# A change to a kernel

A Trainium2 kernel in raw Bass. Each change is traced through the code before it is run; then its result is given, and at the end why.

## The inputs

From the reference program:

~~~python
D_MODEL = 1024
BATCH = 1
SEQ = 1024
DEPTH = 1
DEC_BATCH = 8
DEC_SEQ = 16
PAST_LEN = 512
CHUNK = 64
Q_BLOCK = 128
EPS = 1e-6
D_FF = 2816
MLA_HEADS = 8
Q_LORA = 384
KV_LORA = 256
NOPE_DIM = 64
ROPE_DIM = 32
MLA_V_DIM = 64
ROPE_THETA = 10000.0
FOX_HEADS = 8
FOX_HEAD_DIM = 64
FOX_W = FOX_HEADS * FOX_HEAD_DIM
MIX_W = MLA_HEADS * MLA_V_DIM + FOX_W
IN_COLS = Q_LORA + KV_LORA + ROPE_DIM + 3 * FOX_W + FOX_HEADS
kernel_name = "mla_fox_macaron_streaming_step"
_drawn_inputs = setup_inputs
def setup_inputs(seed: int = 0) -> dict:
    key = jax.random.key(seed)
    ks = jax.random.split(key, 32)
    f32 = jnp.float32
    def nrm(k, shape, scale=1.0):
        return jax.random.normal(k, shape, f32) * scale
    def gain(k, n):
        return 1.0 + 0.02 * jax.random.normal(k, (DEPTH, n), f32)
    return {
        "x_prompt": nrm(ks[0], (BATCH, SEQ, D_MODEL)),
        "x_sample": nrm(ks[1], (DEC_BATCH, DEC_SEQ, D_MODEL)),
        "cache_mla_ckv": nrm(ks[2], (DEPTH, DEC_BATCH, PAST_LEN, KV_LORA)),
        "cache_mla_krope": nrm(ks[3], (DEPTH, DEC_BATCH, PAST_LEN, ROPE_DIM)),
        "cache_fox_k": nrm(ks[4], (DEPTH, DEC_BATCH, PAST_LEN, FOX_HEADS, FOX_HEAD_DIM)),
        "cache_fox_v": nrm(ks[5], (DEPTH, DEC_BATCH, PAST_LEN, FOX_HEADS, FOX_HEAD_DIM)),
        "cache_fox_logf": jax.nn.log_sigmoid(3.0 + nrm(ks[6], (DEPTH, DEC_BATCH, PAST_LEN, FOX_HEADS))),
        "g_ffn1_pre": gain(ks[7], D_MODEL),
        "g_ffn1_post": gain(ks[8], D_MODEL),
        "w_ffn1_gu": nrm(ks[9], (DEPTH, D_MODEL, 2 * D_FF), D_MODEL ** -0.5),
        "w_ffn1_down": nrm(ks[10], (DEPTH, D_FF, D_MODEL), D_FF ** -0.5),
        "g_mix_pre": gain(ks[11], D_MODEL),
        "g_mix_post": gain(ks[12], D_MODEL),
        "w_in": nrm(ks[13], (DEPTH, D_MODEL, IN_COLS), D_MODEL ** -0.5),
        "b_forget": 3.0 + 0.1 * nrm(ks[14], (DEPTH, FOX_HEADS)),
        "g_q_latent": gain(ks[15], Q_LORA),
        "w_q_up": nrm(ks[16], (DEPTH, Q_LORA, MLA_HEADS * (NOPE_DIM + ROPE_DIM)), Q_LORA ** -0.5),
        "g_kv_latent": gain(ks[17], KV_LORA),
        "w_kv_up": nrm(ks[18], (DEPTH, KV_LORA, MLA_HEADS * (NOPE_DIM + MLA_V_DIM)), KV_LORA ** -0.5),
        "w_out": nrm(ks[19], (DEPTH, MIX_W, D_MODEL), MIX_W ** -0.5),
        "g_ffn2_pre": gain(ks[20], D_MODEL),
        "g_ffn2_post": gain(ks[21], D_MODEL),
        "w_ffn2_gu": nrm(ks[22], (DEPTH, D_MODEL, 2 * D_FF), D_MODEL ** -0.5),
        "w_ffn2_down": nrm(ks[23], (DEPTH, D_FF, D_MODEL), D_FF ** -0.5),
    }
def setup_inputs(seed=0):
    import zlib
    import numpy as np
    out = dict(_drawn_inputs(seed))
    spreads = {}
    factors = {'g_ffn1_pre': 3.283,
     'g_ffn1_post': 4.945,
     'g_mix_post': 11.92,
     'g_q_latent': 8.0,
     'g_kv_latent': 3.02,
     'g_ffn2_pre': 21.505,
     'g_ffn2_post': 34.792,
     'cache_fox_logf': 4.089}
    for name, (base, spread) in spreads.items():
        noise = np.random.default_rng([zlib.crc32(name.encode()), seed]).standard_normal(out[name].shape)
        drawn = base * np.exp(spread * noise) if base else spread * noise
        out[name] = __import__('jax').numpy.asarray(drawn.astype(out[name].dtype))
    for name, factor in factors.items():
        out[name] = (out[name] * factor).astype(out[name].dtype)
    return out
~~~

## The kernel

This version passes the check below. Parts that the changes do not touch are left out, as marked.

~~~python
import numpy as np
import concourse.bass as bass
from concourse import mybir
from contextlib import ExitStack
F32, F32R, BF16 = mybir.dt.float32, mybir.dt.float32r, mybir.dt.bfloat16
ACT, ALU, AX = mybir.ActivationFunctionType, mybir.AluOpType, mybir.AxisListType
P = 128
D = 1024
KD = D // P
SEQ, DECB, DECT, PAST = 1024, 8, 16, 512
T = SEQ + DECB * DECT
TT = T // P
PT = SEQ // P
TG, GN = 3, T // 3
FF = 2816
FC = FF // P
FB = 2
NB = FC // FB
EPS = 1e-6
HALF = 512
# ... lines 21 to 29 left out
                def _(pool):
                    for s in self.sems:
                        pool.sem_clear(s)
# ... lines 33 to 37 left out
    def sem(self, name):
        self.sems.append(self.ctx.enter_context(self.nc.semaphore(f"{self.tag}_{name}")))
        return self.sems[-1]
    def block(self):
        return self.nc.Block()
def plain(ap):
    return ap.bitcast(F32)
def split_product(pe, out, w_hi, w_lo, x_hi, x_lo, first, last):
    pe.matmul(out, w_hi, x_hi, start=first, stop=False)
    pe.matmul(out, w_hi, x_lo, start=False, stop=False)
    return pe.matmul(out, w_lo, x_hi, start=False, stop=last)
class Region:
    def __init__(self, nc, tag, start, size):
        self.nc, self.tag, self.at, self.end = nc, tag, start, start + size
    def take(self, name, shape, dt=F32):
        size = int(np.prod(shape[1:])) * 4
        assert self.at + size <= self.end
        part = self.nc.alloc_sbuf_tensor_at(f"{self.tag}_{name}", shape, dt, offset=self.at)
        self.at += size
        return part
class Boundary:
    def __init__(self, k, name, acc, acc_ready, ident, xT_hi, xT_lo, post, pre, buffers, flips):
        self.acc, self.acc_ready, self.ident, self.xT_hi, self.xT_lo = acc, acc_ready, ident, xT_hi, xT_lo
        self.post, self.pre, self.flips = post, pre, flips
        self.gain, self.resid, self.normed_rows, self.junk = [
            [buffers[i].take(f"{name}_{what}{m}", [P, D])[:, :] for m in range(2)] for i, what in enumerate(("gain", "resid", "normed", "junk"))]
        self.lag = 2 if post else 0
        self.steps = TT + (self.lag + 2 if pre else 0)
# ... lines 66 to 81 stand in the diff
    def load_and_store(self, sp, end=TT, start=0):
# ... lines 83 to 90 stand in the diff
        for m, t in self.stages(s):
            if m == 1 and self.post:
                act.wait_ge(self.summed, t + 1)
            else:
                self.acc_ready(act, t)
            if t:
                act.wait_ge(self.squared[m], t)
            act.activation(self.junk[m], self.acc[:, t, :], ACT.Square, accum_out=self.ssq[:, m, t:t + 1]).then_inc(self.squared[m], 1)
# ... lines 99 to 102 left out
        if self.pre is not None and 0 <= t < TT:
            for h in range(2):
                act.wait_ge(self.flipped, 2 * t + h + 1)
                act.activation(self.xT_hi[:, 4 * h:4 * h + 4, t * P:t * P + P], self.flips[(2 * t + h) % 4].rearrange("p (k n) -> p k n", k=4),
                               ACT.Copy).then_inc(self.hi_ok, 1)
    def dve(self, dve, s):
# ... lines 109 to 113 left out
        if self.pre is not None and 0 <= t < TT:
            for h in range(2):
                cols = slice(t * P, t * P + P)
                dve.wait_ge(self.hi_ok, 2 * t + h + 1)
                dve.tensor_tensor(self.xT_lo[:, 4 * h:4 * h + 4, cols], self.flips[(2 * t + h) % 4].rearrange("p (k n) -> p k n", k=4),
                                  plain(self.xT_hi[:, 4 * h:4 * h + 4, cols]), ALU.subtract).then_inc(self.lo_ok, 1)
# ... lines 120 to 122 left out
        for m, t in self.stages(s):
            if t == 0:
                dve.wait_ge(self.gain_in[m], 16)
            if m and t >= 2:
                dve.wait_ge(self.flipped, 2 * (t - 2) + 2)
# ... lines 128 to 137 stand in the diff
            if t >= 2:
                pe.wait_ge(self.lo_ok, 2 * (t - 2) + h + 1)
            for c in range(4):
                kk = 4 * h + c
                last = pe.transpose(self.flips[(2 * t + h) % 4][:, c * P:c * P + P], self.normed_rows[t % 2][:, kk * P:kk * P + P], self.ident[:, :])
            last.then_inc(self.flipped, 1)
def gate_up_source(w_gu):
    return w_gu.rearrange("(k p) (s f n) -> p k s f n", p=P, s=2, n=P)
def load_gate_up(sp, raw, w_gu, at, loaded):
    for s in range(2):
        sp.dma_start(raw[:, :, s * P:s * P + P], gate_up_source(w_gu)[:, :, s, at, :].rearrange("p k f n -> p (k f) n")).then_inc(loaded, 16)
def feed_forward(nc, tag, ident, acc, xT_hi, xT_lo, w_gu, w_down, gu_raw, gu_in, rows_of, entry_pre, exit_post, exit_pre, load_next):
    with Tools(nc, tag) as k:
# ... lines 151 to 166 left out
        prod = k.sb("prod", [P, 2, GN])
# ... lines 168 to 172 left out
        hi_ok = k.sem("hi_ok")
        W = FB + 1
        lo_ok = k.sem("lo_ok")
        GU = FB * TG
        gu_ready = k.sem("gu_ready")
# ... lines 178 to 186 left out
        LAST = NB - 1
# ... lines 188 to 192 left out
        entry = Boundary(k, "entry", acc, row_there, ident, xT_hi, xT_lo, None, entry_pre,
                         borrowed("dn_hi", "dn_lo", "a_hi", "a_lo"),
                         [down_ps[:, n, :] for n in range(4)]) if rows_of else None
        leave = Boundary(k, "exit", acc, row_summed, ident, xT_hi, xT_lo, exit_post, exit_pre,
                         borrowed("gu_raw0", "gu_raw1", "gu_hi0", "gu_hi1"),
                         [gate_ps[:, 0, :], gate_ps[:, 1, :], up_ps[:, 0, :], up_ps[:, 1, :]])
        with k.block() as block:
            @block.sync
            def _(sp):
                def gate_up(i, ahead, j):
                    sp.wait_ge(lo_ok, i * W + (ahead * W + j + 1))
                    load_gate_up(sp, gu_raw[j], w_gu, bass.ds(i * FB + (ahead * FB + j), 1), gu_in[j])
                def down(i, ahead):
                    sp.wait_ge(lo_ok, i * W + (ahead * W + W))
                    sp.dma_start(dn_raw[:, :, :], dn_src[:, bass.ds(i * FB + ahead * FB, FB), :]).then_inc(dn_in, 16)
                if rows_of:
                    for t in range(TT):
# ... lines 210 to 225 stand in the diff
            def _(pool):
                def gate_up(i, ahead, j):
                    pool.wait_ge(hi_ok, i * W + (ahead * W + j + 1))
                    pool.tensor_tensor(gu_lo[j][:, :, :], gu_raw[j][:, :, :], plain(gu_hi[j][:, :, :]), ALU.subtract).then_inc(lo_ok, 1)
                def down(i):
                    pool.wait_ge(hi_ok, i * W + W)
                    pool.tensor_tensor(dn_lo[:, :, :], dn_raw[:, :, :], plain(dn_hi[:, :, :]), ALU.subtract).then_inc(lo_ok, 1)
                pool.sem_inc(lo_ok, W)
                for j in range(FB):
                    gate_up(0, 0, j)
                with pool.Fori(0, LAST) as i:
                    down(i)
                    for j in range(FB):
                        gate_up(i, 1, j)
                down(LAST)
# ... lines 241 to 243 left out
            def _(act):
                def gate_up(i, ahead, j):
                    act.wait_ge(gu_in[j], i * 32 + (ahead * 32 + 32))
                    act.wait_ge(gu_ready, i * GU + (ahead * GU + TG * (j + 1)))
                    act.activation(gu_hi[j][:, :, :], gu_raw[j][:, :, :], ACT.Copy).then_inc(hi_ok, 1)
                def units(i):
                    for j in range(FB):
                        for g in range(TG):
                            u = j * TG + g
                            act.wait_ge(gu_ready, i * GU + (GU + u + 1))
                            act.activation(silu[:, u % 2, :], gate_ps[:, u % 2, 0:GN], ACT.Silu).then_inc(silu_ok, 1)
                            act.wait_ge(prod_ok, i * GU + (2 + u + 1))
                            act.activation(a_hi[:, j, g * GN:g * GN + GN], prod[:, u % 2, :], ACT.Copy).then_inc(a_hi_ok, 1)
                        if j == 0:
                            act.wait_ge(dn_in, i * 16 + 16)
                            act.wait_ge(down_ready, i * DU + 1)
                            act.activation(dn_hi[:, :, :], dn_raw[:, :, :], ACT.Copy).then_inc(hi_ok, 1)
# ... lines 261 to 268 stand in the diff
                        gate_up(i, 1, j)
                units(LAST)
                for s in range(leave.steps):
                    leave.act(act, s)
            @block.vector
            def _(dve):
                def units(i):
                    for j in range(FB):
                        for g in range(TG):
                            u = j * TG + g
                            dve.wait_ge(silu_ok, i * GU + (u + 1))
                            dve.tensor_tensor(prod[:, u % 2, :], up_ps[:, u % 2, 0:GN], silu[:, u % 2, :], ALU.mult).then_inc(prod_ok, 1)
                            dve.wait_ge(a_hi_ok, i * GU + (u + 1))
                            dve.tensor_tensor(a_lo[:, j, g * GN:g * GN + GN], prod[:, u % 2, :], plain(a_hi[:, j, g * GN:g * GN + GN]),
                                              ALU.subtract).then_inc(a_lo_ok, 1)
# ... lines 284 to 294 left out
                for s in range(entry.steps if entry else 0):
                    entry.dve(dve, s)
# ... lines 297 to 299 left out
                with dve.Fori(1, LAST) as i:
# ... lines 301 to 303 left out
                units(LAST)
                for s in range(leave.steps + 1):
                    if s < TT:
                        down(LAST, s)
                    if s:
# ... lines 309 to 315 stand in the diff
                    pe.wait_ge(prod_ok, i * GU + (u + 1))
                    toks = slice(g * GN, g * GN + GN)
                    for s, bank in enumerate((gate_ps, up_ps)):
# ... lines 319 to 325 stand in the diff
                    pe.wait_ge(a_lo_ok, i * GU + ((FB - 1) * TG + t * P // GN + 1))
                    for h in range(2):
                        m = 2 * t + h
                        pe.wait_ge(added, i * DU + (m + 1))
                        for j in range(FB):
                            last = split_product(pe, down_ps[:, m % DR, :], a_hi[:, j, t * P:t * P + P], a_lo[:, j, t * P:t * P + P],
                                                 dn_hi[:, j, h * HALF:h * HALF + HALF], dn_lo[:, j, h * HALF:h * HALF + HALF], j == 0, j == FB - 1)
                        last.then_inc(down_ready, 1)
                def block_products(i, first=False):
# ... lines 335 to 344 stand in the diff
                for t in range(TT):
                    down(0, t)
                with pe.Fori(1, LAST) as i:
                    block_products(i)
                    for t in range(TT):
                        down(i, t)
                block_products(LAST)
                AFTER = 4
                for t in range(TT + AFTER):
                    if t < TT:
                        down(LAST, t)
                    if leave.pre is not None and t >= AFTER:
                        leave.pe(pe, t - AFTER)
QL, KVL, ROPE, NOPE, VD = 384, 256, 32, 64, 64
H = 8
FW = H * 64
QW = NOPE + ROPE
IN_COLS = QL + KVL + ROPE + 3 * FW + H
FOX_AT = QL + KVL + ROPE
GATE_AT = IN_COLS - H
QC, KC = QL // P, KVL // P
KH = KD // 2
def load_in_group(sp, raw, w_in, columns, loaded):
    src = w_in.rearrange("(k p) n -> p k n", p=P)
    for h in range(2):
        at = 0
        for c0, w in columns:
            sp.dma_start(raw[h][:, :, at:at + w], src[:, h * KH:h * KH + KH, c0:c0 + w]).then_inc(loaded[h], 16)
            at += w
def input_projection(nc, tag, w_in, raw, raw_at, first_in, xT_hi, xT_lo, fox_rows, cq, ckv, gate):
    cols = [[(FOX_AT + n * FW, FW)] for n in range(3)] + [[(0, QL), (GATE_AT, H)], [(QL, KVL + ROPE)]]
    width = [sum(w for _, w in c) for c in cols]
    NG = len(cols)
    R = 3
    with Tools(nc, tag) as k:
        stage = k.sb("stage", [P, R, HALF])
        k.sb("before_raw", [P, (raw_at - nc.sbuf_base) // 4])
        assert nc.sbuf_base == raw_at
        k.sb("raw_place", [P, 2 * KH * HALF])
        hi = [k.sb(f"hi{h}", [P, KH, HALF], F32R) for h in range(2)]
        lo = [k.sb(f"lo{h}", [P, KH, HALF], F32R) for h in range(2)]
        prod = k.ps("prod", [P, R, HALF])
# ... lines 387 to 393 stand in the diff
        with k.block() as block:
            @block.sync
# ... lines 396 to 402 stand in the diff
                            sp.wait_ge(taken, R + n * TT + t + 1)
                            sp.dma_start(fox_rows[n, t * P:t * P + P, :], stage[:, t % R, :]).then_inc(stored[t % R], 16)
                for s in range(R):
                    sp.wait_ge(stored[s], 3 * TT // R * 16)
# ... lines 407 to 431 stand in the diff
                                dve.wait_ge(stored[t % R], 16 * (n * TT // R + t // R))
                            dve.tensor_copy(stage[:, t % R, :], prod[:, t % R, :]).then_inc(taken, 1)
                        elif n == 3:
                            dve.tensor_copy(gate[:, t, :], prod[:, t % R, QL:QL + H])
                            dve.tensor_copy(cq[:, t, :], prod[:, t % R, 0:QL]).then_inc(taken, 1)
                        else:
                            dve.tensor_copy(ckv[:, t, :], prod[:, t % R, 0:KVL + ROPE]).then_inc(taken, 1)
            @block.tensor
            def _(pe):
# ... lines 441 to 455 stand in the diff
                for n in range(3, NG):
                    group(n, width[n])
def latents(nc, tag, ident, cq, ckv, gate, g_q, g_kv, b_forget, w_q_up, w_kv_up, cos_sin, q_rows, kv_rows, region, krope, logf, ckv_out, krope_out, logf_out):
    R = 3
    HQ = H * QW // 2
    with Tools(nc, tag) as k:
# ... lines 462 to 464 left out
        z, mag, e, lnp = [k.sb(n, [P, TT, H]) for n in ("z", "mag", "e", "lnp")]
# ... lines 466 to 474 left out
        prod = k.ps("prod", [P, 4, HALF])
        w_at = [k.sem(f"w_at{n}") for n in range(2)]
        consts_in, w_hi, w_q_lo, w_kv_lo, squared, mean_ok, root_ok, rstd_ok, normed, flipped, hi_ok, lo_ok, made, taken, rotated, roped = [
            k.sem(n) for n in ("consts_in", "w_hi", "w_q_lo", "w_kv_lo", "squared", "mean_ok", "root_ok", "rstd_ok", "normed", "flipped", "hi_ok", "lo_ok",
                               "made", "taken", "rotated", "roped")]
        zed, magged, exped, lned, gated, key_rotated, key_roped, stored = [
            k.sem(n) for n in ("zed", "magged", "exped", "lned", "gated", "key_rotated", "key_roped", "stored")]
# ... lines 482 to 485 left out
        with k.block() as block:
            @block.sync
            def _(sp):
                sp.dma_start(gq_bc[:, :], g_q.partition_broadcast(P)).then_inc(consts_in, 16)
                sp.dma_start(gkv_bc[:, :], g_kv.partition_broadcast(P)).then_inc(consts_in, 16)
                sp.dma_start(bf_bc[:, :], b_forget.partition_broadcast(P)).then_inc(consts_in, 16)
                sp.dma_start(cs[:, :, :, :], cos_sin).then_inc(consts_in, 16)
                sp.dma_start(q_raw[:, :, :], w_q_up.rearrange("(k p) n -> p k n", p=P)).then_inc(w_at[0], 16)
# ... lines 494 to 503 stand in the diff
                pool.wait_ge(w_hi, 1)
                pool.tensor_tensor(q_lo[:, :, :], q_raw[:, :, :], plain(q_hi[:, :, :]), ALU.subtract).then_inc(w_q_lo, 1)
            @block.scalar
            def _(act):
                def evacuate(t):
                    for h in range(2):
                        n = made_by(t - 1) + h
                        act.wait_ge(made, n + 1)
                        act.activation(q_rows[:, t, h * HQ:h * HQ + HQ], prod[:, n % 4, 0:HQ], ACT.Copy).then_inc(taken, 1)
                    for h in range(2 if t < PT else 0):
                        n = made_by(t - 1) + 2 + h
                        act.wait_ge(made, n + 1)
                        act.activation(kv_rows[:, t, h * HALF:h * HALF + HALF], prod[:, n % 4, :], ACT.Copy).then_inc(taken, 1)
                def split_high(t):
                    for m, (_, _, hi, _, pieces) in enumerate(both):
                        act.wait_ge(flipped, 2 * t + m + 1)
                        if t >= R:
                            act.wait_ge(made, made_by(t - R))
                        act.activation(hi[:, t % R, :, :], flip[:, (2 * t + m) % 4, 0:pieces * P].rearrange("p (k n) -> p k n", n=P), ACT.Copy).then_inc(hi_ok, 1)
                for t in range(TT + 2):
# ... lines 524 to 529 left out
                        act.activation(root[:, t, :], mean[:, t, :], ACT.Sqrt).then_inc(root_ok, 1)
                    for n, (raw, hi) in enumerate(((q_raw, q_hi), (kv_raw, kv_hi))):
                        if t == n:
                            act.wait_ge(w_at[n], 16)
                            act.activation(hi[:, :, :], raw[:, :, :], ACT.Copy).then_inc(w_hi, 1)
                    if 0 <= t - 1 < TT:
# ... lines 536 to 547 stand in the diff
                    for m, (_, _, hi, lo, pieces) in enumerate(both):
                        dve.wait_ge(hi_ok, 2 * t + m + 1)
                        dve.tensor_tensor(lo[:, t % R, :, :], flip[:, (2 * t + m) % 4, 0:pieces * P].rearrange("p (k n) -> p k n", n=P),
                                          plain(hi[:, t % R, :, :]), ALU.subtract).then_inc(lo_ok, 1)
                def rope(t):
                    dve.wait_ge(taken, made_by(t - 1) + 2)
# ... lines 554 to 559 left out
                    for n, (x, y) in enumerate(((q1, c), (q2, s), (q1, s), (q2, c))):
                        last = dve.tensor_tensor(rot[:, n, :, :], x, y, ALU.mult)
# ... lines 562 to 565 left out
                for t in range(TT + 2):
                    if t < TT:
# ... lines 568 to 575 left out
                        for m, (rows, w, _, _, _) in enumerate(both):
                            gain = (gq_bc, gkv_bc)[m]
                            dve.scalar_tensor_tensor(rows[:, t, 0:w], rows[:, t, 0:w], rstd[:, t, m:m + 1], gain[:, :], ALU.mult, ALU.mult).then_inc(normed, 1)
                    if t == 1:
                        dve.wait_ge(w_hi, 2)
                        dve.tensor_tensor(kv_lo[:, :, :], kv_raw[:, :, :], plain(kv_hi[:, :, :]), ALU.subtract).then_inc(w_kv_lo, 1)
                    if 0 <= t - 1 < TT:
                        split_low(t - 1)
                    if t == 2:
                        c, s = cs[:, :, 0, :], cs[:, :, 1, :]
                        dve.tensor_tensor(rot_k[:, :, 0, :], x1, c, ALU.mult)
                        dve.tensor_tensor(rot_k[:, :, 1, :], x2, s, ALU.mult)
                        dve.tensor_tensor(rot_k[:, :, 2, :], x1, s, ALU.mult)
                        dve.tensor_tensor(rot_k[:, :, 3, :], x2, c, ALU.mult).then_inc(key_rotated, 1)
                        dve.wait_ge(key_rotated, 1)
# ... lines 591 to 600 stand in the diff
                    for m, (rows, _, _, _, pieces) in enumerate(both):
                        pe.wait_ge(normed, 2 * t + m + 1)
                        if t >= 2:
                            pe.wait_ge(lo_ok, 2 * (t - 2) + m + 1)
                        for c in range(pieces):
                            last = pe.transpose(flip[:, (2 * t + m) % 4, c * P:c * P + P], rows[:, t, c * P:c * P + P], ident[:, :])
                        last.then_inc(flipped, 1)
                def up(t, m, w_hi_, w_lo_, width):
                    _, _, hi, lo, pieces = both[m]
                    pe.wait_ge(lo_ok, 2 * t + m + 1)
# ... lines 611 to 643 left out
def prompt_attention(nc, tag, ident, ident_bf, mask_bf, kdim, scale, loaded, load_count, stage_head, stage_ops, v_of, o_rows, o_at):
    with Tools(nc, tag) as k:
# ... lines 646 to 676 left out
        def prep_parts(b, r):
            st, hi, lo = (q_st, qT_hi, qT_lo) if r % 2 == 0 else (k_st, kT_hi, kT_lo)
            cols = slice(r // 2 * HALF, r // 2 * HALF + HALF)
            return st[b], hi[b][0:kdim, cols], lo[b][0:kdim, cols]
        with k.block() as block:
            @block.gpsimd
            def _(pool):
                for b in range(2):
                    pool.memset(nmax[b][:, :, :], 0.0).then_inc(cleared, 1)
                    pool.memset(v_st[b][:, :, VD:VD + 1], 1.0).then_inc(cleared, 1)
                if load_count:
                    pool.wait_ge(loaded, load_count * 16)
                with pool.Fori(0, PAIRS) as i:
                    for b in range(2):
                        pool.wait_ge(prepared, i * (2 * PREP) + (b + 1) * PREP)
                        stage_head(pool, i * 2 + b, q_st[b], k_st[b], staged)
                        pool.wait_ge(pv_ok, i * (2 * NCH) + (b + 1) * NCH)
                        pool.tensor_copy(v_st[b][:, :, 0:VD], v_of(i * 2 + b)).then_inc(v_staged, 1)
            @block.scalar
            def _(act):
# ... lines 697 to 701 left out
                def preparation(n, b, step):
                    for r in PREP_AT.get(step, ()):
                        _, hi, _ = prep_parts(b, r)
# ... lines 705 to 729 left out
            def _(dve):
                def preparation(n, b, step):
                    for r in PREP_AT.get(step, ()):
                        _, hi, lo = prep_parts(b, r)
# ... lines 734 to 739 left out
                    if step in ROWS_AT:
                        g = ROWS_AT[step]
                        cols = slice(g * HALF, g * HALF + HALF)
# ... lines 743 to 778 left out
            def _(pe):
# ... lines 780 to 785 left out
                def preparation(n, b, step):
# ... lines 787 to 794 left out
                    for t in MAX_AT.get(step, ()):
# ... lines 796 to 800 left out
                        cols = (t + 1) * P
# ... lines 802 to 865 left out
def fox_prompt(nc, ident, ident_bf, mask_bf, tri, ones, logf, rows, loaded, o_rows):
    scale = 64 ** -0.5
    with Tools(nc, "decay") as k:
        q_decay = k.sb("q_decay", [P, PT, H, 2])
        k_decay = k.sb("k_decay", [P, PT, H, 2])
        with Tools(nc, "cumsum") as c:
# ... lines 872 to 876 left out
            before = c.sb("before", [P, PT, H])
            summed, step = c.sem("summed"), c.sem("step")
            with k.block() as block:
                @block.tensor
                def _(pe):
                    every = logf[:, 0:PT, :]
                    pe.matmul(within[:, :, :], tri, every, start=True, stop=True)
                    pe.matmul(totals[:, :, :], ones, every, start=True, stop=True).then_inc(summed, 1)
# ... lines 885 to 932 left out
            def _(sp):
                sp.dma_start(logs_in[:, :, :, :], cache_logf.rearrange("b (p r) h -> p b r h", r=CK)).then_inc(rows_in, 16)
                tail = slice(SEQ, T)
                sp.dma_start(fq[:, :], fox_rows[0, tail, :]).then_inc(rows_in, 16)
                sp.dma_start(fk[:, :], fox_rows[1, tail, :]).then_inc(rows_in, 16)
                sp.dma_start(cn[:, :], ckv_out[tail, :]).then_inc(rows_in, 16)
                sp.dma_start(kn[:, :], krope_out[tail, :]).then_inc(rows_in, 16)
                sp.dma_start(s["w_kv"][:, :, :], w_kv_up.rearrange("(k p) n -> p k n", p=P)).then_inc(rows_in, 16)
                sp.dma_start(new_logs[:, :, :], logf_out[tail, :].rearrange("(b t) h -> t b h", t=NEW)).then_inc(rows_in, 16)
                sp.dma_start(sel_low, select).then_inc(sel_at, 16)
                sp.dma_start(sel_high, select).then_inc(sel_at, 16)
                sp.wait_ge(sel_at, 32)
            @block.gpsimd
            def _(pool):
                pool.memset(s["qbd"][:, :, :, :], 0.0).then_inc(ready, 1)
                pool.memset(ones[:, :], 1.0).then_inc(ready, 1)
# ... lines 949 to 1030 left out
def sample_attention(nc, ident, ident_bf, mask_bf, head_pick, s, cache_ckv, cache_krope, cache_fk, cache_fv, fox_rows, ckv_out, o_rows, prompt_rows, prompt_loaded):
    with Tools(nc, "dec") as k:
# ... lines 1033 to 1084 left out
        with k.block() as block:
            @block.sync
            def _(sp):
                with sp.Fori(0, DECB // 2) as i:
                    for b in range(2):
                        def cache_of(src):
                            return src[bass.ds(i * 2 + b, 1), :, :].rearrange("b (p r) n -> p (b r) n", r=CK)
                        sp.wait_ge(flip_ready, i * (2 * FLIPS) + (b + 1) * FLIPS)
                        sp.dma_start(kr[b][:, :, :], cache_of(cache_krope)).then_inc(keys_in[b], 16)
                        sp.dma_start(fk[b][:, :, :], cache_of(cache_fk)).then_inc(keys_in[b], 16)
                        sp.wait_ge(kept, i * 2 + (b + 1))
                        sp.dma_start(ckv_in[b][:, :, :], cache_of(cache_ckv)).then_inc(keys_in[b], 16)
                        sp.wait_ge(pv_ok, i * 4 + (2 * b + 2))
                        sp.dma_start(fv[b][:, :, :], cache_of(cache_fv)).then_inc(values_in[b], 16)
                        new = bass.ds((i * 2 + b) * NEW + SEQ, NEW)
                        sp.dma_start(cn[b][:, :], ckv_out[new, :]).then_inc(values_in[b], 16)
                        sp.dma_start(vn[b][:, :], fox_rows[2, new, :]).then_inc(values_in[b], 16)
            @block.gpsimd
            def _(pool):
                with pool.Fori(0, DECB // 2) as i:
                    for b in range(2):
                        n = i * 2 + b
                        pool.wait_ge(s_ready, i * 4 + (2 * b + 2))
                        pool.tensor_copy(qc[b][:, :, :].unsqueeze(2), s["qcT"][:, :, bass.ds(n, 1), :, :].rearrange("p c b h t -> p c b (h t)")).then_inc(staged, 1)
                        pool.tensor_copy(qr[b][:, :].unsqueeze(1), s["qrT"][:, bass.ds(n, 1), :, :].rearrange("p b h t -> p b (h t)")).then_inc(staged, 1)
                        pool.tensor_copy(qf[b][:, :, :].unsqueeze(2), s["qbd"][:, :, bass.ds(n, 1), :]).then_inc(staged, 1)
                        pool.tensor_copy(qa[b][:, :].unsqueeze(1), s["aug_l"][:, bass.ds(n, 1), :]).then_inc(staged, 1)
# ... lines 1112 to 1118 left out
            def _(act):
# ... lines 1120 to 1125 left out
                def exponents(i2, b):
                    act.wait_ge(max_ok, i2 * 4 + (2 * b + 2))
                    for m in range(2):
                        act.activation(p_sb[m][:, :], span[m], ACT.Exp, bias=nmax[:, b, m:m + 1],
                                       scale=QW ** -0.5 if m == 0 else 1.0, accum_out=total[:, b, m:m + 1]).then_inc(exp_ok, 1)
# ... lines 1131 to 1265 left out
                def _(sp):
                    load_fox_rows(sp, fox_rows, prompt_rows, prompt_loaded)
# ... lines 1268 to 1287 left out
                def _(dve):
                    for n, (b, m) in enumerate(units):
                        dve.wait_ge(hop, n + 1)
                        if m == 0:
                            dve.tensor_copy(olT[:, :, :, b, :], banks[m][:, 0:KVL].rearrange("p (c h t) -> p c h t", c=KC, t=NEW)).then_inc(hopped, 1)
                        else:
                            dve.tensor_copy(ofT[:, :, b, :], banks[m][0:64, 0:P].rearrange("p (h t) -> p h t", t=NEW)).then_inc(hopped, 1)
                    dve.wait_ge(hop, len(units) + 1)
                    dve.tensor_copy(o_rows[:, PT, 0:HALF], mla_out)
                    dve.tensor_copy(o_rows[:, PT, HALF:D], fox_out)
def output_projection(nc, tag, ident, w_out, xT_hi, xT_lo, acc, post, pre, load_next):
    RAW = 4
    with Tools(nc, tag) as k:
        hi = k.sb("hi", [P, KD, D], F32R)
        lo = k.sb("lo", [P, KD, D], F32R)
        raw_at = nc.sbuf_base
        raw = k.sb("raw", [P, RAW, D])
        more_at = nc.sbuf_base
        k.sb("more", [P, 4, D])
        prod = k.ps("prod", [P, 2, HALF])
        flip = k.ps("flip", [P, 2, HALF])
        leave_flip = k.ps("leave_flip", [P, 4, HALF])
        w_at = [k.sem(f"w_at{s}") for s in range(RAW)]
        w_lo = [k.sem(f"w_lo_{n}") for n in ("pool", "dve")]
        w_hi, flipped, hi_ok, lo_ok, made, taken = [k.sem(n) for n in ("w_hi", "flipped", "hi_ok", "lo_ok", "made", "taken")]
# ... lines 1313 to 1322 left out
        with k.block() as block:
            @block.sync
            def _(sp):
                for c in range(KD):
                    if c >= RAW:
                        sp.wait_ge(w_lo[c % 2], (c - RAW) // 2 + 1)
                    sp.dma_start(raw[:, c % RAW, :], src[:, c, :]).then_inc(w_at[c % RAW], 16)
                leave.load_first(sp)
                leave.load_and_store(sp, TT - 2)
                sp.wait_ge(made, 2 * TT)
                load_next(sp)
                leave.load_and_store(sp, TT, TT - 2)
# ... lines 1335 to 1351 left out
            def _(pool):
                for c in range(0, KD, 2):
                    split_weight(pool, c)
                for t in range(TT):
                    leave.pool(pool, t)
            @block.vector
            def _(dve):
                def split_low(t):
                    for h in range(2):
                        dve.wait_ge(hi_ok, 2 * t + h + 1)
                        dve.tensor_tensor(xT_lo[:, 4 * h:4 * h + 4, t * P:t * P + P], flip[:, h, :].rearrange("p (k n) -> p k n", k=4),
                                          plain(xT_hi[:, 4 * h:4 * h + 4, t * P:t * P + P]), ALU.subtract).then_inc(lo_ok, 1)
# ... lines 1364 to 1375 left out
            def _(pe):
                def turn(t):
                    for h in range(2):
                        if t:
                            pe.wait_ge(lo_ok, 2 * (t - 1) + h + 1)
                        for c in range(4):
                            kk = 4 * h + c
# ... lines 1383 to 1402 left out
def layer(nc, x_prompt, x_sample, cache_ckv, cache_krope, cache_fk, cache_fv, cache_logf, g1_pre, g1_post, w1_gu, w1_down,
# ... lines 1404 to 1411 left out
    with Tools(nc, "all") as k:
# ... lines 1413 to 1421 left out
                def _(sp):
                    sp.dma_start(ident[:, :], identity).then_inc(consts_in, 16)
                    sp.dma_start(wide[:, :], masks).then_inc(consts_in, 16)
                    sp.dma_start(tri[:, :], triangle).then_inc(consts_in, 16)
                    sp.dma_start(head_pick[:, :], pick).then_inc(consts_in, 16)
                @block.vector
                def _(dve):
                    dve.wait_ge(consts_in, 64)
                    dve.memset(ones[:, :], 1.0)
                    dve.tensor_copy(ident_bf[:, :], ident[:, :])
                    dve.tensor_copy(mask_bf[:, :], wide[:, :])
        acc = k.sb("acc", [P, TT, D])
        xT_at = nc.sbuf_base
        xT_hi, xT_lo = k.sb("xT_hi", [P, KD, T], F32R), k.sb("xT_lo", [P, KD, T], F32R)
# ... lines 1436 to 1451 left out
        with Tools(nc, "mix") as m:
            fox_loaded = m.sem("fox_loaded")
            logf, krope = m.sb("logf", [P, TT, H]), m.sb("krope", [P, TT, ROPE])
# ... lines 1455 to 1466 left out
                    def _(dve):
                        dve.tensor_copy(q_sample[:, :], q_rows[:, PT, :])
# ... lines 1469 to 1480 left out
def kernel(**inputs):
# ... lines 1482 to 1514 left out
    y, ckv, krope, fox, logf = (r[f"out_{n}"] for n in outs)
# ... lines 1516 to 1520 left out
~~~

## The check

Each version is built for the chip and then run in the instruction-level simulator with its race detector on. The run must end, and the outputs must be finite and agree with the reference within bounds. A version can fail by a data race, a semaphore race, a deadlock, NaN or inf, wrong values, a read of memory that it has not written, or a refusal by the build. The simulator fills memory that was never written with NaN and refuses most reads of bytes that still belong to an earlier tile. The race detector takes semaphore waits and drains, with what follows from them, as order. Queue order serves between TensorE's matmuls and transposes, except in the row-tile case below; on another engine it does not order a compute instruction's write after an earlier compute instruction's read, whatever the distance. It also counts as data races, when nothing orders them, two engines on one PSUM bank and 32-partition quadrant, reads included; two matmuls from different row tiles of one tiling mode into one bank and quadrant; and two Pool instructions in which different Q7 cores both read or both write the same 16 partitions, the cores being counted from each operand's start partition. A wait on an engine's compute instruction covers its earlier compute instructions. Most reads of SBUF or PSUM bytes last written under another tensor's name are refused, padding included.

## Change 1, to the kernel above

~~~diff
--- before.py
+++ after.py
@@ -66,16 +66,20 @@
         stats = k.sb(f"{name}_stats", [P, 4, 2, TT])
         self.ssq, self.mean, self.root, self.rstd = [stats[:, n, :, :] for n in range(4)]
         self.gain_in = [k.sem(f"{name}_gain_in{m}") for m in range(2)]
-        self.resid_in = [k.sem(f"{name}_resid_in{m}") for m in range(2)]
+        if pre is None:
+            self.resid, self.normed_rows = self.resid + self.normed_rows, None
+        self.ring = len(self.resid)
+        self.resid_in = [k.sem(f"{name}_resid_in{m}") for m in range(self.ring)]
         self.squared, self.mean_ok, self.root_ok, self.rstd_ok, self.normed = [
             [k.sem(f"{name}_{n}_{m}") for m in ("post", "pre")] for n in ("squared", "mean_ok", "root_ok", "rstd_ok", "normed")]
+        self.by_dve = 0 if pre is not None else 2
         self.summed, self.stored, self.flipped, self.hi_ok, self.lo_ok = [k.sem(f"{name}_{n}") for n in ("summed", "stored", "flipped", "hi_ok", "lo_ok")]
     def stages(self, s):
         return [(m, t) for m, t, on in ((0, s, self.post), (1, s - self.lag, self.pre)) if on and 0 <= t < TT]
     def load_first(self, sp):
         if self.post:
             sp.dma_start(self.gain[0], self.post[0].partition_broadcast(P)).then_inc(self.gain_in[0], 16)
-            for t in range(2):
+            for t in range(self.ring):
                 sp.dma_start(self.resid[t], self.post[2](t)).then_inc(self.resid_in[t], 16)
         if self.pre is not None:
             sp.dma_start(self.gain[1], self.pre.partition_broadcast(P)).then_inc(self.gain_in[1], 16)
@@ -83,8 +87,8 @@
         for t in range(start, end):
             sp.wait_ge(self.summed, t + 1)
             sp.dma_start(self.post[3](t), self.acc[:, t, :]).then_inc(self.stored, 16)
-            if t + 2 < TT:
-                sp.dma_start(self.resid[t % 2], self.post[2](t + 2)).then_inc(self.resid_in[t % 2], 16)
+            if t + self.ring < TT:
+                sp.dma_start(self.resid[t % self.ring], self.post[2](t + self.ring)).then_inc(self.resid_in[t % self.ring], 16)
         if end == TT:
             sp.wait_ge(self.stored, 16 * TT)
     def act(self, act, s):
@@ -128,10 +132,18 @@
             dve.wait_ge(self.rstd_ok[m], t + 1)
             dst = self.normed_rows[t % 2] if m else self.acc[:, t, :]
             dve.scalar_tensor_tensor(dst, self.acc[:, t, :], self.rstd[:, m, t:t + 1], self.gain[m], ALU.mult, ALU.mult).then_inc(self.normed[m], 1)
+        if s == TT - 1:
+            for t in range(TT - self.by_dve, TT):
+                self.add(dve, t)
+    def add(self, eng, t):
+        eng.wait_ge(self.normed[0], t + 1)
+        eng.wait_ge(self.resid_in[t % self.ring], 16 * (t // self.ring + 1))
+        if t == TT - self.by_dve:
+            eng.wait_ge(self.summed, t)
+        eng.tensor_tensor(self.acc[:, t, :], self.acc[:, t, :], self.resid[t % self.ring], ALU.add).then_inc(self.summed, 1)
     def pool(self, pool, t):
-        pool.wait_ge(self.normed[0], t + 1)
-        pool.wait_ge(self.resid_in[t % 2], 16 * (t // 2 + 1))
-        pool.tensor_tensor(self.acc[:, t, :], self.acc[:, t, :], self.resid[t % 2], ALU.add).then_inc(self.summed, 1)
+        if t < TT - self.by_dve:
+            self.add(pool, t)
     def pe(self, pe, t):
         pe.wait_ge(self.normed[1], t + 1)
         for h in range(2):
@@ -210,16 +222,15 @@
                         sp.dma_start(acc[:, t, :], rows_of(t)).then_inc(row_in[t], 16)
                         if t == 0:
                             entry.load_first(sp)
-                        if t in (1, 4):
-                            gate_up(0, 0, t // 3)
+                        if t in (2, TT - 1):
+                            gate_up(0, 0, t // (TT - 1))
                 down(0, 0)
                 with sp.Fori(0, LAST) as i:
                     for j in range(FB):
                         gate_up(i, 1, j)
                     down(i, 1)
-                sp.wait_ge(lo_ok, LAST * W + (W + FB))
+                sp.wait_ge(gu_ready, LAST * GU + (2 * GU))
                 leave.load_first(sp)
-                sp.wait_ge(gu_ready, LAST * GU + (2 * GU))
                 load_next(sp)
                 leave.load_and_store(sp)
             @block.gpsimd
@@ -261,8 +272,8 @@
                 for s in range(entry.steps if entry else FB):
                     if entry:
                         entry.act(act, s)
-                    if s < FB:
-                        gate_up(0, 0, s)
+                    if s in ((2, 6) if entry else (0, 1)):
+                        gate_up(0, 0, int(s not in (0, 2)))
                 with act.Fori(0, LAST) as i:
                     units(i)
                     for j in range(FB):
@@ -309,7 +320,7 @@
                         leave.dve(dve, s - 1)
             @block.tensor
             def _(pe):
-                def gate_up(i, j, g):
+                def gate_up(i, j, g, between=lambda s: None):
                     u = j * TG + g
                     if g == 0:
                         pe.wait_ge(lo_ok, i * W + (W + j + 1))
@@ -319,7 +330,9 @@
                         for kk in range(KD):
                             last = split_product(pe, bank[:, u % 2, 0:GN], gu_hi[j][:, kk, s * P:s * P + P], gu_lo[j][:, kk, s * P:s * P + P],
                                                  xT_hi[:, kk, toks], xT_lo[:, kk, toks], kk == 0, kk == KD - 1)
-                    last.then_inc(gu_ready, 1)
+                        if s == 1:
+                            last.then_inc(gu_ready, 1)
+                        between(s)
                 def down(i, t):
                     if t == 0:
                         pe.wait_ge(lo_ok, i * W + (W + W))
@@ -335,10 +348,13 @@
                     for j in range(FB):
                         for g in range(TG):
                             if first and entry and j == 0:
-                                for t in range(g * TT // TG, (g + 1) * TT // TG):
+                                size = TT // TG
+                                for t in range(g * size + (2 if g else 0), (g + 1) * size):
                                     entry.pe(pe, t)
-                                pe.wait_ge(entry.lo_ok, 2 * (g + 1) * TT // TG)
-                            gate_up(i, j, g)
+                                pe.wait_ge(entry.lo_ok, 2 * (g + 1) * size)
+                                gate_up(i, j, g, lambda s: entry.pe(pe, (g + 1) * size + s) if g + 1 < TG else None)
+                            else:
+                                gate_up(i, j, g)
                 pe.sem_inc(gu_ready, GU)
                 pe.sem_inc(down_ready, 1)
                 block_products(0, True)
@@ -387,7 +403,7 @@
         w_at = [first_in] + [[k.sem(f"w_at{n}{h}") for h in range(2)] for n in range(1, NG)]
         hi_ok = k.sem("hi_ok")
         lo_ok = k.sem("lo_ok")
-        half_used = k.sem("half_used")
+        piece_used = k.sem("piece_used")
         tile_ok = k.sem("tile_ok")
         taken = k.sem("taken")
         stored = [k.sem(f"stored{s}") for s in range(R)]
@@ -396,7 +412,7 @@
             def _(sp):
                 for n in range(NG):
                     if n + 1 < NG:
-                        sp.wait_ge(lo_ok, 2 * n + 2)
+                        sp.wait_ge(lo_ok, KD * n + KD)
                         load_in_group(sp, raw, w_in, cols[n + 1], w_at[n + 1])
                     if n < 3:
                         for t in range(TT):
@@ -407,25 +423,26 @@
             @block.scalar
             def _(act):
                 for n in range(NG):
-                    for h in range(2):
-                        act.wait_ge(w_at[n][h], 16 * len(cols[n]))
+                    for c in range(KD):
+                        h, kk = divmod(c, KH)
+                        if kk == 0:
+                            act.wait_ge(w_at[n][h], 16 * len(cols[n]))
                         if n:
-                            act.wait_ge(half_used, n) if h == 0 else act.wait_ge(tile_ok, n * TT)
-                        act.activation(hi[h][:, :, 0:width[n]], raw[h][:, :, 0:width[n]], ACT.Copy).then_inc(hi_ok, 1)
-            @block.gpsimd
-            def _(pool):
-                for n in range(1, NG):
-                    for h in range(2):
-                        pool.wait_ge(hi_ok, 2 * n + h + 1)
-                        pool.tensor_tensor(lo[h][:, :, 0:width[n]], raw[h][:, :, 0:width[n]], plain(hi[h][:, :, 0:width[n]]), ALU.subtract).then_inc(lo_ok, 1)
+                            act.wait_ge(piece_used, (n - 1) * (KD - 1) + c + 1) if c < KD - 1 else act.wait_ge(tile_ok, n * TT)
+                        act.activation(hi[h][:, kk, 0:width[n]], raw[h][:, kk, 0:width[n]], ACT.Copy).then_inc(hi_ok, 1)
             @block.vector
             def _(dve):
+                def split_low(n):
+                    for c in range(KD):
+                        h, kk = divmod(c, KH)
+                        dve.wait_ge(hi_ok, n * KD + c + 1)
+                        dve.tensor_tensor(lo[h][:, kk, 0:width[n]], raw[h][:, kk, 0:width[n]], plain(hi[h][:, kk, 0:width[n]]), ALU.subtract).then_inc(lo_ok, 1)
                 dve.sem_inc(taken, R)
-                for h in range(2):
-                    dve.wait_ge(hi_ok, h + 1)
-                    dve.tensor_tensor(lo[h][:, :, :], raw[h][:, :, :], plain(hi[h][:, :, :]), ALU.subtract).then_inc(lo_ok, 1)
+                split_low(0)
                 for n in range(NG):
                     for t in range(TT):
+                        if t == TT - 1 and n + 1 < NG:
+                            split_low(n + 1)
                         dve.wait_ge(tile_ok, n * TT + t + 1)
                         if n < 3:
                             if n or t >= R:
@@ -441,15 +458,14 @@
                 def group(n, w):
                     for t in range(TT):
                         pe.wait_ge(taken, n * TT + (t + 1))
-                        for h in range(2):
+                        for c in range(KD):
+                            h, kk = divmod(c, KH)
                             if t == 0:
-                                pe.wait_ge(lo_ok, n * 2 + (h + 1))
-                            for kk in range(KH):
-                                c = h * KH + kk
-                                last = split_product(pe, prod[:, t % R, 0:w], xT_hi[:, c, t * P:t * P + P], xT_lo[:, c, t * P:t * P + P],
-                                                     hi[h][:, kk, 0:w], lo[h][:, kk, 0:w], c == 0, c == KD - 1)
-                            if t == TT - 1 and h == 0:
-                                last.then_inc(half_used, 1)
+                                pe.wait_ge(lo_ok, n * KD + (c + 1))
+                            last = split_product(pe, prod[:, t % R, 0:w], xT_hi[:, c, t * P:t * P + P], xT_lo[:, c, t * P:t * P + P],
+                                                 hi[h][:, kk, 0:w], lo[h][:, kk, 0:w], c == 0, c == KD - 1)
+                            if t == TT - 1 and c < KD - 1:
+                                last.then_inc(piece_used, 1)
                         last.then_inc(tile_ok, 1)
                 with pe.Fori(0, 3) as n:
                     group(n, HALF)
@@ -494,10 +510,10 @@
                 sp.dma_start(kv_raw[:, :, :], w_kv_up.rearrange("(k p) n -> p k n", p=P)).then_inc(w_at[1], 16)
                 sp.wait_ge(key_roped, 2)
                 sp.dma_start(krope_out.rearrange("(t p) n -> p t n", p=P), krope[:, :, :]).then_inc(stored, 16)
+                sp.wait_ge(gated, 1)
+                sp.dma_start(logf_out.rearrange("(t p) n -> p t n", p=P), logf[:, :, :]).then_inc(stored, 16)
                 sp.wait_ge(normed, 2 * TT)
                 sp.dma_start(ckv_out.rearrange("(t p) n -> p t n", p=P), ckv[:, :, 0:KVL]).then_inc(stored, 16)
-                sp.wait_ge(gated, 1)
-                sp.dma_start(logf_out.rearrange("(t p) n -> p t n", p=P), logf[:, :, :]).then_inc(stored, 16)
                 sp.wait_ge(stored, 48)
             @block.gpsimd
             def _(pool):
@@ -536,12 +552,13 @@
                         split_high(t - 1)
                     if t >= 2:
                         evacuate(t - 2)
-                act.wait_ge(zed, 1)
-                act.activation(mag[:, :, :], z[:, :, :], ACT.Abs).then_inc(magged, 1)
-                act.wait_ge(magged, 1)
-                act.activation(e[:, :, :], mag[:, :, :], ACT.Exp, scale=-1.0).then_inc(exped, 1)
-                act.wait_ge(exped, 1)
-                act.activation(lnp[:, :, :], e[:, :, :], ACT.Ln, bias=1.0).then_inc(lned, 1)
+                    if t == 5:
+                        act.wait_ge(zed, 1)
+                        act.activation(mag[:, :, :], z[:, :, :], ACT.Abs).then_inc(magged, 1)
+                        act.wait_ge(magged, 1)
+                        act.activation(e[:, :, :], mag[:, :, :], ACT.Exp, scale=-1.0).then_inc(exped, 1)
+                        act.wait_ge(exped, 1)
+                        act.activation(lnp[:, :, :], e[:, :, :], ACT.Ln, bias=1.0).then_inc(lned, 1)
             @block.vector
             def _(dve):
                 def split_low(t):
@@ -591,10 +608,11 @@
                         dve.tensor_tensor(krope[:, :, 0:ROPE // 2], rot_k[:, :, 0, :], rot_k[:, :, 1, :], ALU.subtract).then_inc(key_roped, 1)
                         dve.tensor_tensor(krope[:, :, ROPE // 2:ROPE], rot_k[:, :, 2, :], rot_k[:, :, 3, :], ALU.add).then_inc(key_roped, 1)
                         dve.tensor_tensor(z[:, :, :], gate[:, :, :], bf_bc[:, :].unsqueeze(1).broadcast_to([P, TT, H]), ALU.add).then_inc(zed, 1)
+                    if t == 7:
+                        dve.wait_ge(lned, 1)
+                        dve.scalar_tensor_tensor(logf[:, :, :], z[:, :, :], 0.0, lnp[:, :, :], ALU.min, ALU.subtract).then_inc(gated, 1)
                     if t >= 2:
                         rope(t - 2)
-                dve.wait_ge(lned, 1)
-                dve.scalar_tensor_tensor(logf[:, :, :], z[:, :, :], 0.0, lnp[:, :, :], ALU.min, ALU.subtract).then_inc(gated, 1)
             @block.tensor
             def _(pe):
                 def turn(t):
~~~

### Trace

**Step 1. Hunks, in order.**
- `Boundary.__init__`: for `pre is None`, `resid` becomes four buffers (resid and normed). New names are `ring`, `by_dve` and a longer `resid_in`. `load_first` fills `ring` buffers.
- `load_and_store`: reload distance and slot go from 2 to `ring`.
- `dve`/`add`/`pool`: the last `by_dve` adds move from Pool to Vector; `summed`, `resid_in`, `normed[0]`.
- Feed-forward sync: initial gate/up loads at t=2 and 8; `leave.load_first` now follows the `gu_ready` wait.
- Feed-forward scalar: initial `gate_up` at s=2, 6 (with an entry) or 0, 1.
- Tensor `gate_up`: `between` hook; `block_products` interleaves `entry.pe` with products.
- `input_projection`: splits per K piece, `piece_used` replaces `half_used`, Pool block removed, Vector does all low splits.
- `latents`: logf chain moved into the loops (t=5 on Scalar, t=7 on Vector), logf store before the ckv store.

**Step 2. Four residual buffers.** With `pre` None, `exit_normed0/1` live in the third borrowed area, `gu_hi0`. Who can still read `gu_hi0` when the DMA lands? The Pool low split and the gate/up matmuls. Sync now waits `gu_ready >= LAST*GU + 2*GU`. With LAST=10 and GU=6 that is 72, against `pe.sem_inc(gu_ready, GU)` = 6 plus 11 blocks × 6 = 66, total 72. It is reachable and means every product is complete. The tensor queue waited `lo_ok` for both j, so Pool's reads of raw and hi are covered, which also replaces the removed `lo_ok` wait. The size matches: two [P,1024] fp32 buffers are 8192 B, as are 8×256 fp32. Writer and reader use the same `exit_normed` names. `normed_rows = None` is indexed only for m=1 or in `pe`, both absent without `pre`.

**Step 3. Ring counts, TT=9.** First loads give `resid_in[0..3]` = 16. Reloads: t=0 loads row 4 in slot 0, t=1 row 5, t=2 row 6, t=3 row 7 in slot 3, t=4 row 8 in slot 0. The add waits are t=4: slot 0 ≥ 32; t=7: slot 3 ≥ 32; t=8: slot 0 ≥ 48. All are met. Each reload follows `summed >= t + 1`, so the slot's reader has finished; two DMAs on one slot semaphore are separated by that reader.

**Step 4. Two engines on `summed`.** Could a Vector increment satisfy a wait meant for Pool? Pool adds t=0..6, giving 7. Vector at t=7 runs `eng.wait_ge(self.summed, t)`, so ≥ 7 comes before its first increment, then 8 and 9. Every wait value therefore has a single meaning. With `pre` None, `steps` is 9 and the loop over `steps + 1` calls `leave.dve` with 0..8, so `s == TT - 1` is reached. Vector's in-place add waits its own `normed[0]`, which orders the read after its write. Pool needs only `normed[0]` up to 7, issued already: no cycle. With `by_dve` 0 the range is empty and `t == 9` never occurs.

**Step 5. Start of feed-forward.** `t // (TT - 1)` is 0 at t=2 and 1 at t=8. Sync waits `lo_ok` ≥ 1 and 2 against Pool's initial 3. Scalar: s=2 gives j=0, s=6 gives j=1; without entry, s=0 gives 0 and s=1 gives `int(1 not in (0,2))` = 1. `gu_in[j] >= 32` comes from two DMAs and `gu_ready` ≥ 3, 6 from the initial 6. `hi_ok` order stays j=0, 1, as Pool expects.

**Step 6. Interleaved transposes.** With size 3, g=0 runs `entry.pe` 0,1,2, waits `entry.lo_ok` 6, then products with pe(3) after the gate bank and pe(4) after the up bank. g=1 runs pe(5), waits 12, then 6 and 7 in between. g=2 runs pe(8), waits 18. All nine run once, in order. The lambda is called inside its own iteration, so g is current. Banks: flips are `down_ps`, products are `gate_ps`/`up_ps`; `between` runs after a bank's kk loop, so no accumulation is open in a shared bank.

Does anything cycle? g=0 needs tile 2 split. The full step code is partly left out, but `steps` = 11 fits splitting tile s-2 at step s, so s=4. There Vector then waits `flipped` 6, given by pe(2). Products need Pool's first low split, from Scalar at s=2, already passed. At s=5 `flipped` 8 comes from pe(3), whose predecessors are just those products. At s=6 tile 4 comes from pe(4). At s=7 tile 5 comes from pe(5), needing `normed` 6, made at s=5. The product u=2 waits `prod_ok` 3, from Vector's units after the entry; all transposes precede it. No cycle. xT tiles 3 and up are written while columns 0..383 are read: disjoint.

**Step 7. Projection, pieces of hi and lo.** Scalar group 1, c=0 waits `piece_used` 1; c=6 waits 7; c=7 waits `tile_ok` 9. Group 2, c=0 waits 8. The tensor queue gives seven increments per group on the last tile, each on the third matmul of its piece. So hi[c] is overwritten only after its last read, and Vector's lo[c] follows through `hi_ok`. Vector's older read of hi[c] is ordered by `lo_ok`, the matmuls and `piece_used`. Raw reload waits `lo_ok` 8n+8, which covers both readers. Group 3 has two column DMAs per half: wait 32.

**Step 8. Can Vector's `split_low(n + 1)` before tile 8 block the matmuls it needs?** Tile 8 of group 0 waits `taken` 9; Vector has 3+8 = 11. So tile 8 completes, `tile_ok` 9 arrives and piece 7 is split. Group 1 tile 0 needs `taken` 10, tile 1 needs 11, tile 2 needs 12 after Vector evacuates tile 8. Banks agree, since 9 mod 3 is 0. Sync loaded group 1 after `lo_ok` 8, before its stores. Group 2's load comes after store 8 of group 0, which needs `taken` 12; Vector passes that before group 1. For group 4, sync reaches n=3 after `taken` 30, with `lo_ok` 32 already met. Removing the Pool block leaves `lo_ok` with one incrementer. The stage slots' `stored` counts are unchanged.

**Step 9. Latents.** Scalar t=5 waits `zed`, incremented by Vector at t=2, which needs Scalar only through t=2. Vector t=7 waits `lned`; Scalar at t=5 has no dependence on Vector t=7. Vector's read of its own z is ordered through `zed`, Scalar and `lned`. Sync stores logf after `gated` and ckv after `normed` 18; `stored` 48 still counts three DMAs. Function values do not depend on place: a table load is inserted where a set changes.

**Step 10. Forecast.** No fault is found. The riskiest new access is the residual DMA into the `gu_hi0` bytes, closed by `sp.wait_ge(gu_ready, LAST * GU + (2 * GU))`; next is the shared `summed`, closed by `eng.wait_ge(self.summed, t)`. The remaining risk lies in left-out lines of the boundary steps. The version is expected to pass.

Verdict before the run: it passes the check (chance of passing: 90 in 100).

### Result

The version passed the check.

## Why change 1 passed

A near version failed with a data race:

~~~text
RaceCondition: Single-core race (core 0)
READ(ffn2_gu_hi0) without proper synchronization with prior op WRITE(ffn2_exit_normed0_10391) that updates ffn2_exit_resid_in2 to 16, but this READ only waited on ffn2_exit_resid_in2 >= 0 since its last clear or decrement (40 increments before that are not counted). The prior op is SDMA packets on HWDGE queue of SP (qSPDynamicHW) engines 0,1,2,3,4,5,6,7,8,9,10,11,12,13,14,15 (#283 on engine 0).
[cut]
~~~

From that version to this one:

~~~diff
--- before.py
+++ after.py
@@ -230,7 +230,6 @@
                         gate_up(i, 1, j)
                     down(i, 1)
-                sp.wait_ge(lo_ok, LAST * W + (W + FB))
+                sp.wait_ge(gu_ready, LAST * GU + (2 * GU))
                 leave.load_first(sp)
-                sp.wait_ge(gu_ready, LAST * GU + (2 * GU))
                 load_next(sp)
                 leave.load_and_store(sp)
~~~

The decisive place is where the last feed-forward's residual rows now land. With `pre is None`, `self.resid + self.normed_rows` makes the ring four deep. Slots 2 and 3 are the `normed` buffers, which `borrowed(...)` puts on `gu_hi0`.

Gate/up matmuls still read `gu_hi0` in the last block. Before `leave.load_first(sp)`, sync now waits `gu_ready >= LAST * GU + (2 * GU)`, which is 72. The supply is 6 preset plus 11 × 6, so 72 means that every gate/up product has finished.

The near version waited only for `lo_ok >= LAST * W + (W + FB)`, which is 35. `lo_ok` reaches 35 when Pool has split the last gate/up weights, before the matmuls that use them. Its `gu_ready` wait came after the loads.

The message names exactly this: the write to `ffn2_exit_normed0`, counted on `ffn2_exit_resid_in2`, against a read of `ffn2_gu_hi0`. The reader is likely one of those matmuls. The old kernel could use the weaker wait because its first loads filled only the gain and two residual buffers, on `gu_raw0` and `gu_raw1`, whose readers `lo_ok` covers.

The rule comes from code and message: a DMA into borrowed bytes must be ordered after their last compute reader's completion.

The trace in hindsight. The forecast was right. Step 2 decided it: it placed `exit_normed0/1` on `gu_hi0`, recounted 72 and named the wait that the near version made only after the loads.

Step 4, "Pool needs only `normed[0]` up to 7": `add` also waits `resid_in`, for instance slot 2 at 32 for t=6. That reload follows `summed` 3, so no cycle arises.

Step 6, "whose predecessors are just those products": pe(3) follows only the gate-bank half, and also waits `normed[1]` 4 and `entry.lo_ok` 3 and 4.

Steps 6 and 9 rested partly on left-out loop bodies, step 9 also on table-load placement. The pass settles the doubts about the loop bodies for the simulator; no chip run is shown.

To carry over. When a deeper prefetch ring takes over borrowed buffers, list the last reader of every newly covered buffer. Check that the wait before the first DMA counts that reader's completion, here the matmuls and not merely the weight split.
